# A change to a kernel

A Trainium2 kernel in raw Bass. Each change is traced through the code before it is run; then its result is given, and at the end why.

## The inputs

From the reference program:

~~~python
D_MODEL = 1024
BATCH = 1
SEQ = 512
DEPTH = 1
CHUNK = 64
POOL_WIDTH = D_MODEL // 2
POOL_GROUPS = 4
POOL_GROUP_DIM = POOL_WIDTH // POOL_GROUPS
POOL_WINDOWS = (2, 4, 8, 16)
CONV_WIDTH = D_MODEL // 2
CONV_K = 31
D_FF = 4 * D_MODEL
IN_COLS = POOL_WIDTH + 2 * CONV_WIDTH + 2 * D_MODEL
EPS = 1e-6
NSA_HEADS = 8
NSA_KV_GROUPS = 2
NSA_HPG = NSA_HEADS // NSA_KV_GROUPS
NSA_HEAD_DIM = 64
N_NSA_BRANCH = 3
CMP_LEN = 32
CMP_STRIDE = 16
CMP_HIDDEN = 128
SLC_LEN = 64
SLC_TOPK = 16
WINDOW = 512
Q_BLOCK = 128
FORCE_SCORE = 1.0e4
GLA_HEADS = 4
GLA_DK = 64
GLA_DV = 128
GLA_GATE_RANK = 16
GLA_GATE_TAU = 16.0
GLA_CHUNK = 64
ROPE_THETA = 500000.0
ROPE_DIM = NSA_HEAD_DIM // 4
D_FF_2 = (8 * D_MODEL + 3 * 256 - 1) // (3 * 256) * 256
NEG_INF = -1e30
NSA_Q_COLS = NSA_HEADS * NSA_HEAD_DIM
NSA_KV_COLS = N_NSA_BRANCH * 2 * NSA_KV_GROUPS * NSA_HEAD_DIM
NSA_GATE_COLS = NSA_HEADS * N_NSA_BRANCH
GLA_QK_COLS = GLA_HEADS * GLA_DK
GLA_V_COLS = GLA_HEADS * GLA_DV
def setup_inputs(seed=0):
    out = dict(first_inputs(seed))
    for name, value in second_inputs(seed + 1).items():
        if name != "x":
            out[name + "_2"] = value
    return out
def setup_inputs(seed=0):
    import zlib
    import numpy as np
    out = dict(_drawn_inputs(seed))
    spreads = {}
    factors = {'conv_b': 2.851,
     'conv_ln_b': 5.95,
     'norm_mix_2': 6.48,
     'cmp_pe_k_2': 8.0,
     'cmp_pe_v_2': 38.038,
     'cmp_k_w1_2': 3.97,
     'cmp_k_w2_2': 4.038,
     'gla_gate_b_2': 5.708,
     'gla_norm_2': 8.0,
     'norm_ffn_2': 17.057}
    for name, (base, spread) in spreads.items():
        noise = np.random.default_rng([zlib.crc32(name.encode()), seed]).standard_normal(out[name].shape)
        drawn = base * np.exp(spread * noise) if base else spread * noise
        out[name] = jnp.asarray(drawn.astype(out[name].dtype))
    for name, factor in factors.items():
        out[name] = (out[name] * factor).astype(out[name].dtype)
    return out
~~~

## The kernel

This version passes the check below. Parts that the changes do not touch are left out, as marked.

~~~python
import numpy as np
import concourse.bass as bass
from concourse import mybir
from contextlib import ExitStack
P = 128
T = 512
D = 1024
KT = D // P
TT = T // P
POOL_G = 4
CONV_K = 31
CONV_C = 512
CC = CONV_C // P
EPS = 1e-6
SLAB = 256
HEADS, HD = 8, 64
# ... lines 17 to 22 left out
C2_Q, C2_KV, C2_GATE, C2_QG, C2_KG, C2_VG, C2_LR, C2_RG, C2_MG = 0, 512, 1280, 1304, 1560, 1816, 2328, 2344, 2856
# ... lines 24 to 36 left out
    def inc(self, ins):
        self.n += 1
        ins.then_inc(self.sem, 1)
    def wait(self, eng, back=0):
        eng.wait_ge(self.sem, self.n - back + self.extra)
    def enter(self, i, per):
        self.extra, self.start, self.per = i * per, self.n, per
    def leave(self, times):
        assert self.n - self.start == self.per, (self.n - self.start, self.per)
        self.n, self.extra = self.start + self.per * times, 0
# ... lines 47 to 57 left out
    for base in (0, HD):
# ... lines 59 to 78 left out
def build(nc, a, out):
    f32, f32r, bf16 = mybir.dt.float32, mybir.dt.float32r, mybir.dt.bfloat16
    ALU, ACT, AX = mybir.AluOpType, mybir.ActivationFunctionType, mybir.AxisListType
    ADD, SUB, MUL, MAX = ALU.add, ALU.subtract, ALU.mult, ALU.max
    def at(name, shape, dt, kb):
        return nc.alloc_sbuf_tensor_at(name, [P] + shape, dt, offset=16512 + int(kb * KB))
    def f(ap):
# ... lines 86 to 94 stand in the diff
    PV, CW = at("param_cols", [P], f32, CB + 2), at("conv_cols", [P], f32, CB + 2.5)
# ... lines 96 to 104 left out
    SB = 105
    SQ = [at(f"sq{i}", [T], f32, SB + 2 * i) for i in range(2)]
    HS = [at(f"h_now{i}", [T], f32, SB + 4 + 2 * i) for i in range(2)]
# ... lines 108 to 119 left out
    UP = [at(f"u_padded{i}", [16 + T], f32, R1 + (72.5, 84.5)[i]) for i in range(2)]
# ... lines 121 to 129 left out
    G = [nc.alloc_psum_tensor(f"gemm{i}", [P, T], f32) for i in range(4)]
    M = [nc.alloc_psum_tensor(f"misc{i}", [P, T], f32) for i in range(4)]
    ctx = ExitStack()
    sems = {}
    def S(name):
# ... lines 135 to 141 stand in the diff
            [("up0", 4, 2), ("up1", 4, 2), ("down0", 4, 2), ("up2", 4, 2), ("down1", 4, 2), ("up3", 4, 2),
# ... lines 143 to 145 left out
        PH[name] = (s_at, n, b_at, bps)
        s_at, b_at = s_at + n, b_at + n * bps
    N_SLABS = s_at
    BLOCKS_BEFORE = []
# ... lines 150 to 155 stand in the diff
        return evac[m % 4], m // 4 + 2 + i * (per // 4)
    def col(name, j=0, h=False):
        return PV[:, ROW0[name] + j:ROW0[name] + j + 1]
    def tiles(ap):
        return ap.rearrange("(k p) c -> p k c", p=P)
    w_in, w_po, w_co, w_o = (tiles(a[n][0]) for n in ("w_in", "w_pool_out", "w_conv_out", "w_o"))
    w_up, w_down = tiles(a["w_up"][0]), tiles(a["w_down"][0])
    ds = bass.ds
    block = ctx.enter_context(nc.Block())
    CONST_DMAS = 5
    ONEB, GTH, GATES = at("one", [1], f32, CB + 8), at("gate_tanh_small", [TT, 24], f32, CB + 8.125), at("gates", [TT, 24], f32, CB + 8.5)
# ... lines 167 to 183 left out
    QR, QT = at("q_raw", [4, T], f32, R1 + 66), at("q_rope", [4, T], f32, R1 + 32)
    KR, VT = at("k_rope", [2, T], f32, R1 + 74), at("v_tokens", [2, TT, P], f32, R1 + 78)
    RAWC = at("kv_cmp_raw", [2, T], f32, R1 + 82)
    COS, SIN = at("cos", [T], f32, SB + 8), at("sin", [T], f32, R1 + 86)
    OBHI, OBLO = at("ob_hi", [4, T], f32r, R1 + 40), at("ob_lo", [4, T], f32r, R1 + 48)
# ... lines 189 to 205 left out
    FS = at("o_factor", [HEADS], f32, R1 + 86.875)
    OAHI, OALO = at("oa_hi", [4, T], f32r, R1 + 66), at("oa_lo", [4, T], f32r, R1 + 32)
    FG = [at(f"ffn_now{i}", [T], f32, R1 + 82 + 2 * i) for i in range(2)]
    OTK = at("out_tokens", [TT, D], f32, R1)
    read = [S(f"misc_read{i}") for i in range(4)]
    H2, F2 = 7 * KT, 4 * KT
    @block.sync
# ... lines 213 to 244 stand in the diff
            if ch:
                run(f"down{ch - 1}", w_down, k0=KT * (ch - 1))
# ... lines 247 to 277 stand in the diff
        gate_up("fup2", 2048)
        run("fdown1", w_d, k0=KT)
# ... lines 280 to 284 left out
        sp.wait_ge(S("stored"), 16 * KT)
# ... lines 286 to 313 stand in the diff
            for k in range(KT):
                pe.wait_ge(S("hhi_ready"), hi_base + k + 1)
                for b in range(blocks):
                    for w in (WHI, WLO):
                        nc.tensor.matmul(G[(m + b) % 4][:], w[par][:, k, P * b:P * b + P], HHI[:, k, :],
                                         start=k == 0 and w is WHI, stop=False)
            for b in range(blocks):
                for k in range(KT):
                    pe.wait_ge(S("hlo_ready"), lo_base + k + 1)
                    mm = nc.tensor.matmul(G[(m + b) % 4][:], WHI[par][:, k, P * b:P * b + P], HLO[:, k, :],
# ... lines 324 to 343 stand in the diff
                    pe.wait_ge(ready_sem, base + k + 1)
                x = src[:, k, :] if src is not None else SQ[k % 2][:]
# ... lines 346 to 376 left out
        def half_depth(name, j, hi, lo):
            s0, _, b0, _ = PH[name]
            pe.wait_ge(S("lo_done"), s0 + j + 1)
            for b in range(4):
                m = b0 + 4 * j + b
# ... lines 382 to 388 stand in the diff
        pe.wait_ge(S("conv_done"), CC)
        mean_of_tiles(512, CC, M[0], None, 0, S("ln_mean"), src=CV)
# ... lines 391 to 409 left out
        misc = [Count(x) for x in read]
# ... lines 411 to 416 left out
# ... lines 417 to 423 stand in the diff
# ... lines 424 to 445 left out
        def level(l):
# ... lines 447 to 450 left out
            for hd in range(GLA_H):
                bank, pp = take(hd), GLA_DK * (hd % 2)
# ... lines 453 to 456 left out
        def half(j, b):
            s = s0 + j
# ... lines 459 to 465 stand in the diff
# ... lines 466 to 533 left out
        bank = take(0)
# ... lines 535 to 538 left out
        bank = take(1)
# ... lines 540 to 556 left out
        for t in range(TT):
            bank = take(t // 2) if t % 2 == 0 else bank
# ... lines 559 to 562 left out
        for t in range(TT):
            if t % 2 == 0:
                misc[t // 2].wait(pe)
            bank = take((2 + t) % 4)
# ... lines 567 to 569 left out
        sM, _, mM, _ = PH["merge_a"]
# ... lines 571 to 583 stand in the diff
        def scores(step, g):
            t, q = step // 4, step % 4
            bank, w = take(g), t * P
# ... lines 587 to 591 left out
        def transpose_probs(step, g):
            t, q = step // 4, step % 4
            misc[g].wait(pe)
            bank = take(2)
# ... lines 596 to 598 left out
        def values(i, step, g):
            t, q = step // 4, step % 4
# ... lines 601 to 613 stand in the diff
            gate_matmuls(i, 0, 12)
            done = [12 + 72 * n // (8 * TT) for n in range(8 * TT + 1)]
            for step in range(4 * TT):
# ... lines 617 to 626 left out
# ... lines 627 to 634 stand in the diff
            for t in range(TT):
                mm = nc.tensor.transpose(bank[:, t * P:(t + 1) * P], OA[:, t, k * P:(k + 1) * P], IDENT[:])
            mm.then_inc(S("oa_T"), 1)
# ... lines 638 to 651 stand in the diff
        run("fup0", h(HHI), h(HLO), new_h=(5 * KT, H2 + 2 * KT))
        run("fup1", h(HHI), h(HLO))
# ... lines 654 to 658 left out
        for k in range(KT):
# ... lines 660 to 662 left out
            bank = M[k % 4]
# ... lines 664 to 667 left out
    def _(act):
        for dst, src in [(IDENT[:], a["c_ident"]), (ROWS_T[0:N_ROWS, :], a["rows"]),
                         (CROWS_T[0:CONV_K * CC, :], a["conv_w"][0].rearrange("k (c p) -> (k c) p", p=P))]:
            act.dma_start(dst, src).then_inc(S("rows_loaded"), 16)
        for dst, src in [(RECIP[:], a["c_recip"].rearrange("p (g n) -> p g n", n=16)),
# ... lines 673 to 675 left out
# ... lines 676 to 687 stand in the diff
# ... lines 688 to 695 left out
        def h_hi(base):
            for k in range(KT):
                act.wait_ge(S("hs_ready"), base + k + 1)
                nc.scalar.activation(HHI[:, k, :], HN[:, k, :], ACT.Copy).then_inc(S("hhi_ready"), 1)
        def run(name, evacuate, lo_slab=0, slabs=None):
# ... lines 701 to 711 stand in the diff
# ... lines 712 to 715 left out
        root.inc(nc.scalar.activation(ROOT4[:], SUM4[:], ACT.Sqrt, scale=1.0 / D, bias=EPSB[:]))
# ... lines 717 to 736 stand in the diff
                if g >= 2:
                    act.wait_ge(S("pooled_ready"), g - 1)
# ... lines 739 to 765 stand in the diff
# ... lines 766 to 768 left out
            if c >= 1:
                act.wait_ge(S("silu_ready"), c)
# ... lines 771 to 791 stand in the diff
                nc.scalar.activation(Y[:, j + 4 * i, :], G[m % 4][:], ACT.Copy).then_inc(S("y_ready"), 1)
# ... lines 793 to 832 left out
# ... lines 833 to 843 stand in the diff
            copy_out(m0 + 1 + j, QG[:, j, :], scale=GLA_DK ** -0.5)
# ... lines 845 to 964 left out
        sM, _, mM, _ = PH["merge_a"]
# ... lines 966 to 972 stand in the diff
                A_(GT[:, bl + 4 * i, :], G[m % 4][:], ACT.Tanh, scale=0.5).then_inc(evac[m % 4], 1)
            for step in range(4 * TT):
                t, q = step // 4, step % 4
                w = (t + 1) * P
                for g in range(2):
                    act.wait_ge(S("neg_ready"), 2 * step + g + 1 + 32 * i)
                    act.wait_ge(S("probs_T_full"), 2 * step + 1 + g + 32 * i)
# ... lines 980 to 986 stand in the diff
            A_(KNOW[:], KR[:, 1, :], ACT.Copy).then_inc(S("keys_moved"), 1)
            a_out(3)
# ... lines 989 to 995 stand in the diff
                act.wait_ge(S("sq_added"), base + max(j, 1) + 4 * i)
                A_(SQ[j % 2][:], XT[:, j + 4 * i, :], ACT.Square).then_inc(S("ysq_ready"), 1)
# ... lines 998 to 1000 left out
# ... lines 1001 to 1011 stand in the diff
# ... lines 1012 to 1019 left out
# ... lines 1020 to 1029 stand in the diff
            A_(OTK[:, :, k * P:(k + 1) * P], M[k % 4][:].rearrange("p (t d) -> p t d", d=P), ACT.Copy).then_inc(S("out_ready"), 1)
    @block.vector
    def _(dve):
        V = nc.vector
        V.memset(EPSB[:], EPS).then_inc(S("eps_ready"), 1)
        for n in (128, 512):
            V.memset(INV[n][:], 1.0 / n)
# ... lines 1037 to 1045 stand in the diff
            dve.wait_ge(S("root_ready"), root_at)
# ... lines 1047 to 1050 left out
        def h_lo(base, gain, hi_base=None):
# ... lines 1052 to 1067 left out
        def run(name, evacuate, lo_slab=0, slabs=None):
# ... lines 1069 to 1079 stand in the diff
        for k in range(4, KT):
# ... lines 1081 to 1084 left out
        step.inc(V.reciprocal(ROOT4[:], ROOT4[:]))
# ... lines 1086 to 1092 stand in the diff
        dve.wait_ge(S("cols_ready"), 2)
        for k in range(4):
# ... lines 1095 to 1101 stand in the diff
        V.tensor_copy(CMPMB[:], CMPM32[:]).then_inc(S("masks_ready"), 1)
        tap_at, taps_done = [0] * CC, [0] * CC
        def weave(n, *channels):
            while n and any(taps_done[c] < CONV_K for c in channels):
                for c in channels:
# ... lines 1107 to 1113 left out
                    else:
                        dve.wait_ge(S("vector_step"), tap_at[c])
                        ins = V.scalar_tensor_tensor(y, x, w, y, MUL, ADD)
# ... lines 1117 to 1126 left out
        def pooled(g):
# ... lines 1128 to 1134 left out
            V.tensor_tensor(PLD[:, g, 0:16], TMP16[:], u[:, 16:32], SUB).then_inc(S("pooled_ready"), 1)
# ... lines 1136 to 1178 stand in the diff
            gt = GT[:, k + KT * side, :]
# ... lines 1180 to 1186 stand in the diff
        for c in range(CC):
            step.inc(V.tensor_tensor(CV[:, c, :], CV[:, c, :], RSTD[:], MUL))
# ... lines 1189 to 1199 left out
                gated("pool_out", 5 + c // 2, 0)
# ... lines 1201 to 1207 stand in the diff
        for k in range(KT):
# ... lines 1209 to 1224 stand in the diff
                            gt = GT[:, k + 4 * i + KT * side, :]
                            V.scalar_tensor_tensor(gt, gt, 1.0, G[m % 4][:], ADD, MUL).then_inc(evac[m % 4], 1)
# ... lines 1227 to 1262 left out
        invert(6, (S("y_scaled"), 2 * KT))
# ... lines 1264 to 1273 stand in the diff
        dve.wait_ge(S("masks_small"), 1)
# ... lines 1275 to 1408 left out
        for t in range(TT):
            dve.wait_ge(S("cmp_out_full"), t + 1)
# ... lines 1411 to 1418 stand in the diff
                step.inc(V.reduce_max(NM[q % 2][:, g:g + 1], M[g][:, 0:(s // 4 + 1) * P], AX.X))
# ... lines 1420 to 1423 left out
            for s in range(4 * TT):
# ... lines 1425 to 1431 left out
                    continue
# ... lines 1433 to 1447 stand in the diff
            x = XT[:, j + 4 * i, :]
            V.tensor_tensor(x, x, G[m % 4][:], ADD).then_inc(evac[m % 4], 1)
# ... lines 1450 to 1452 left out
# ... lines 1453 to 1463 stand in the diff
                            V.scalar_tensor_tensor(HS[b][:], SQ[b][:], 1.0, G[m % 4][:], ADD, MUL).then_inc(evac[m % 4], 1)
# ... lines 1465 to 1477 left out
# ... lines 1478 to 1487 stand in the diff
                dve.wait_ge(S("out_T"), k - 1)
            V.scalar_tensor_tensor(HS[k % 2][:], XT[:, k, :], col("norm_final_2", k), RSTD[:], MUL, MUL).then_inc(S("hs_ready"), 1)
    @block.gpsimd
    def _(pool):
        Q = nc.gpsimd
        Q.memset(VP[:, :, 0:30], 0.0).then_inc(S("pads_ready"), 1)
        gstep = Count(S("gpsimd_step"))
        def window_sum(g):
            pool.wait_ge(*evac_at(2 * CC + g))
            src = UP[g % 2]
            for l in range(g + 1):
                sh, lo = 1 << l, (2 << l) - 1
# ... lines 1500 to 1504 left out
                ins = Q.tensor_tensor(dst[:, lo:16 + T], src[:, lo:16 + T], src[:, lo - sh:16 + T - sh], ADD)
# ... lines 1506 to 1509 left out
                src = dst
        pool.wait_ge(S("hlo_ready"), KT)
        for i in range(2):
            Q.memset(UP[i][:, 0:16], 0.0).then_inc(S("pads_ready"), 1)
        for g in range(POOL_G):
# ... lines 1515 to 1521 stand in the diff
                    pool.wait_ge(*evac_at(m - 1, i, 8))
                    pool.wait_ge(S("hlo_ready"), lo_base + k - 1 + 4 * i)
                    Q.tensor_tensor(HS[k % 2][:], GT[:, k + 4 * i, :], GT[:, KT + k + 4 * i, :], ADD).then_inc(S("merged_ready"), 1)
# ... lines 1525 to 1529 left out
            Q.tensor_tensor(HS[k % 2][:], GT[:, k, :], GT[:, KT + k, :], ADD).then_inc(S("merged_ready"), 1)
# ... lines 1531 to 1537 left out
        b0 = PH["wo"][2]
# ... lines 1539 to 1576 left out
# ... lines 1577 to 1589 stand in the diff
# ... lines 1590 to 1609 left out
~~~

## The check

Each version is built for the chip and then run in the instruction-level simulator with its race detector on. The run must end, and the outputs must be finite and agree with the reference within bounds. A version can fail by a data race, a semaphore race, a deadlock, NaN or inf, wrong values, a read of memory that it has not written, or a refusal by the build. The simulator fills memory that was never written with NaN and refuses most reads of bytes that still belong to an earlier tile.

## Change 1, to the kernel above

~~~diff
--- before.py
+++ after.py
@@ -86,9 +86,10 @@
         return ap.bitcast(f32)
     XT = at("x_T", [KT, T], f32, 0)
     HHI, HLO = at("h_hi", [KT, T], f32r, 16), at("h_lo", [KT, T], f32r, 32)
-    RAW = [at(f"w_raw{i}", [KT, SLAB], f32, 48 + 8 * i) for i in range(2)]
-    WHI = [at(f"w_hi{i}", [KT, SLAB], f32r, 64 + 8 * i) for i in range(2)]
-    WLO = [at(f"w_lo{i}", [KT, SLAB], f32r, 80 + 8 * i) for i in range(2)]
+    RING = 3
+    RAW = [at(f"w_raw{i}", [KT, SLAB], f32, 48 + 8 * i) for i in range(RING)]
+    WLO = [at(f"w_lo{i}", [KT, SLAB], f32r, 48 + 8 * i) for i in range(RING)]
+    WHI = [at(f"w_hi{i}", [KT, SLAB], f32r, 72 + 8 * i) for i in range(RING)]
     CB = 96
     IDENT = at("ident", [P], f32, CB)
     INV = {n: at(f"inv{n}", [P], f32, CB + 0.5 * (1 + j)) for j, n in enumerate((1024, 512, 128))}
@@ -135,7 +136,7 @@
         if name not in sems:
             sems[name] = ctx.enter_context(nc.semaphore(name))
         return sems[name]
-    raw_ready = [S("raw_ready0"), S("raw_ready1")]
+    raw_ready = [S(f"raw_ready{i}") for i in range(RING)]
     evac = [S(f"evacuated{i}") for i in range(4)]
     PH, s_at, b_at = {}, 0, 0
     for name, n, bps in [("in", 14, 2), ("pool_out", 2, 4), ("conv_out", 2, 4), ("wo", 4, 2)] + \
@@ -150,6 +151,9 @@
     for s0, n, b0, bps in PH.values():
         BLOCKS_BEFORE += [b0 + j * bps for j in range(n)]
     BLOCKS_BEFORE.append(b_at)
+    PIECES = [4 if PH["nsa"][0] + 3 <= s < PH["nsa"][0] + 5 else 2 for s in range(N_SLABS)]
+    def raw_full(s):
+        return raw_ready[s % RING], 16 * sum(PIECES[s % RING:s + 1:RING])
     def wide(t):
         return t[:].rearrange("p k c -> p (k c)").rearrange("p (k c) -> p k c", c=2 * SLAB)
     def evac_at(m, i=0, per=0):
@@ -213,32 +217,32 @@
     def _(sp):
         for t in range(TT):
             sp.dma_start(XTOK[:, t, :], a["x"][0, t * P:(t + 1) * P, :]).then_inc(S(f"x_loaded{t}"), 16)
-        def load(s, par, pieces, first=False):
-            if not first:
-                sp.wait_ge(S("lo_done"), s - 1)
+        def load(s, pieces):
+            assert len(pieces) == PIECES[s]
+            if s >= RING:
+                sp.wait_ge(S("block_full"), BLOCKS_BEFORE[s - RING + 1])
             for dst, src in pieces:
-                sp.dma_start(dst, src).then_inc(raw_ready[par], 16)
-        def halves(par, w, k0, c0, kts=KT):
-            h = kts // 2
-            return [(RAW[par][:, 0:h, :], w[:, k0:k0 + h, ds(c0, SLAB)]),
-                    (RAW[par][:, h:kts, :], w[:, k0 + h:k0 + kts, ds(c0, SLAB)])]
+                sp.dma_start(dst, src).then_inc(raw_ready[s % RING], 16)
+        def halves(s, w, k0, c0, kts=KT):
+            h, raw = kts // 2, RAW[s % RING]
+            return [(raw[:, 0:h, :], w[:, k0:k0 + h, c0:c0 + SLAB]),
+                    (raw[:, h:kts, :], w[:, k0 + h:k0 + kts, c0:c0 + SLAB])]
         def run(name, w, k0=0, c0=0, kts=KT):
             s0, n = PH[name][0:2]
-            with sp.Fori(0, n // 2) as i:
-                for j in range(2):
-                    load(s0 + j + 2 * i, (s0 + j) % 2, halves((s0 + j) % 2, w, k0, c0 + SLAB * j + 2 * SLAB * i, kts))
+            for j in range(n):
+                load(s0 + j, halves(s0 + j, w, k0, c0 + SLAB * j, kts))
         for c in range(CC):
-            par = c % 2
-            load(c, par, [(RAW[par][:, :, 0:P], w_in[:, :, 512 + c * P:512 + (c + 1) * P]),
-                          (RAW[par][:, :, P:SLAB], w_in[:, :, 1024 + c * P:1024 + (c + 1) * P])], first=c < 2)
-        for j in range(2):
-            load(4 + j, j, halves(j, w_in, 0, SLAB * j))
-        with sp.Fori(0, 4) as i:
-            for j in range(2):
-                load(6 + j + 2 * i, j, halves(j, w_in, 0, 1536 + SLAB * j + 2 * SLAB * i))
+            raw = RAW[c % RING]
+            load(c, [(raw[:, :, 0:P], w_in[:, :, 512 + c * P:512 + (c + 1) * P]),
+                     (raw[:, :, P:SLAB], w_in[:, :, 1024 + c * P:1024 + (c + 1) * P])])
+        for j in range(2):
+            load(4 + j, halves(4 + j, w_in, 0, SLAB * j))
+        for j in range(8):
+            load(6 + j, halves(6 + j, w_in, 0, 1536 + SLAB * j))
         for name, w in (("pool_out", w_po), ("conv_out", w_co)):
             for j in range(2):
-                load(PH[name][0] + j, j, [(wide(RAW[j])[:, k:k + 2, :], w[:, k:k + 2, 2 * SLAB * j:2 * SLAB * (j + 1)]) for k in (0, 2)])
+                s = PH[name][0] + j
+                load(s, [(wide(RAW[s % RING])[:, k:k + 2, :], w[:, k:k + 2, 2 * SLAB * j:2 * SLAB * (j + 1)]) for k in (0, 2)])
         run("wo", w_o)
         for ch in range(4):
             run(f"up{ch}", w_up, c0=1024 * ch)
@@ -247,31 +251,32 @@
         run("down3", w_down, k0=KT * 3)
         w_2 = tiles(a["w_in_2"][0])
         s0 = PH["small"][0]
-        load(s0, 0, [(RAW[0][:, :, 0:32], w_2[:, :, C2_LR:C2_LR + 32]),
-                     (RAW[0][:, :, 32:P], w_2[:, :, C2_GATE:C2_GATE + 96])])
+        raw = RAW[s0 % RING]
+        load(s0, [(raw[:, :, 0:32], w_2[:, :, C2_LR:C2_LR + 32]),
+                  (raw[:, :, 32:P], w_2[:, :, C2_GATE:C2_GATE + 96])])
         for j, c0 in enumerate((C2_QG, C2_KG, C2_VG, C2_VG + SLAB, C2_RG, C2_RG + SLAB,
                                 C2_KV, C2_KV + SLAB, C2_KV + 2 * SLAB)):
-            load(s0 + 1 + j, (1 + j) % 2, halves((1 + j) % 2, w_2, 0, c0))
-        for j in range(2):
-            par = j % 2
-            load(s0 + 10 + j, par, [(RAW[par][:, :, :].rearrange("p k (b g d) -> p k b g d", b=2, g=2)[:, :, b, g, :],
-                                     w_2[:, :, g * 4 * HD + (2 * j + b) * HD:g * 4 * HD + (2 * j + b + 1) * HD])
-                                    for b in range(2) for g in range(2)])
+            load(s0 + 1 + j, halves(s0 + 1 + j, w_2, 0, c0))
+        for j in range(2):
+            raw = RAW[(s0 + 10 + j) % RING]
+            load(s0 + 10 + j, [(raw[:, :, :].rearrange("p k (b g d) -> p k b g d", b=2, g=2)[:, :, b, g, :],
+                                w_2[:, :, g * 4 * HD + (2 * j + b) * HD:g * 4 * HD + (2 * j + b + 1) * HD])
+                               for b in range(2) for g in range(2)])
         run("merge_b", w_2, c0=C2_MG + D)
         run("merge_a", w_2, c0=C2_MG)
         w_ua, w_ub = tiles(a["w_up_nsa_2"][0]), tiles(a["w_up_gla_2"][0])
         s0 = PH["branch2"][0]
-        with sp.Fori(0, 2) as i:
-            for j in range(2):
-                load(s0 + j + 2 * i, j, [(RAW[j][:, 0:4, :], w_ua[:, :, ds(SLAB * j + 2 * SLAB * i, SLAB)]),
-                                         (RAW[j][:, 4:8, :], w_ub[:, :, ds(SLAB * j + 2 * SLAB * i, SLAB)])])
+        for j in range(4):
+            raw = RAW[(s0 + j) % RING]
+            load(s0 + j, [(raw[:, 0:4, :], w_ua[:, :, SLAB * j:SLAB * (j + 1)]),
+                          (raw[:, 4:8, :], w_ub[:, :, SLAB * j:SLAB * (j + 1)])])
         run("wout", tiles(a["w_out_2"][0]))
         w_g, w_u, w_d = (tiles(a[n][0]) for n in ("w_ffn_gate_2", "w_ffn_up_2", "w_ffn_down_2"))
         def gate_up(name, c0):
             s0, n = PH[name][0:2]
-            with sp.Fori(0, n // 2) as i:
+            for i in range(n // 2):
                 for j, w in enumerate((w_g, w_u)):
-                    load(s0 + j + 2 * i, (s0 + j) % 2, halves((s0 + j) % 2, w, 0, c0 + SLAB * i))
+                    load(s0 + j + 2 * i, halves(s0 + j + 2 * i, w, 0, c0 + SLAB * i))
         gate_up("fup0", 0)
         gate_up("fup1", 1024)
         run("fdown0", w_d)
@@ -286,28 +291,27 @@
     @block.tensor
     def _(pe):
         squares = Count(S("sq_used"))
-        def gemm(bank, free, par, kts, col0, hi, lo, ready=None):
-            pe.wait_ge(*free)
-            first = True
+        def gemm(s, m, kts, col0, hi, lo, ready=None):
+            pe.wait_ge(evac[m % 4], m // 4 + 1)
+            bank, first = G[m % 4], True
             for n, kt in enumerate(kts):
                 if ready:
                     ready(n)
                 for w, x in ((WHI, hi), (WHI, lo), (WLO, hi)):
                     last = n == len(kts) - 1 and w is WLO
-                    mm = nc.tensor.matmul(bank[:], w[par][:, kt, col0:col0 + P], x(n), start=first, stop=last)
+                    mm = nc.tensor.matmul(bank[:], w[s % RING][:, kt, col0:col0 + P], x(n), start=first, stop=last)
                     first = False
             mm.then_inc(S("block_full"), 1)
-        def slab(s, par, m, i, per, hi, lo, kts=range(KT), ready=None, blocks=2):
+        def slab(s, hi, lo, kts=range(KT), ready=None):
             pe.wait_ge(S("lo_done"), s + 1)
-            for b in range(blocks):
-                gemm(G[(m + b) % 4], (evac[(m + b) % 4], (m + b) // 4 + 1 + i * (per // 4)), par, kts, P * b, hi, lo,
-                     ready if b == 0 else None)
+            for b in range(2):
+                gemm(s, BLOCKS_BEFORE[s] + b, kts, P * b, hi, lo, ready if b == 0 else None)
         def h(t):
             return lambda n: t[:, n, :]
         def h_ready(base):
             return lambda n: pe.wait_ge(S("hlo_ready"), base + n + 1)
         def first_slab(s, blocks, hi_base, lo_base):
-            par, m = s % 2, BLOCKS_BEFORE[s]
+            par, m = s % RING, BLOCKS_BEFORE[s]
             pe.wait_ge(S("lo_done"), s + 1)
             for b in range(blocks):
                 pe.wait_ge(evac[(m + b) % 4], (m + b) // 4 + 1)
@@ -324,20 +328,13 @@
                                           start=False, stop=k == KT - 1)
                 mm.then_inc(S("block_full"), 1)
         def run(name, hi, lo, kts=range(KT), ready=None, lo_slab=0, slabs=None, new_h=None):
-            s0, n, b0, bps = PH[name]
+            s0, n, _, _ = PH[name]
             n = slabs or n
-            s0, b0 = s0 + lo_slab, b0 + lo_slab * bps
-            if new_h:
-                first_slab(s0, 2, *new_h)
-                slab(s0 + 1, (s0 + 1) % 2, b0 + bps, 0, 0, hi, lo, kts)
-                s0, b0, n = s0 + 2, b0 + 2 * bps, n - 2
-            if n == 2:
-                for j in range(2):
-                    slab(s0 + j, (s0 + j) % 2, b0 + j * bps, 0, 0, hi, lo, kts, ready)
-                return
-            with pe.Fori(0, n // 2) as i:
-                for j in range(2):
-                    slab(s0 + j + 2 * i, (s0 + j) % 2, b0 + j * bps, i, 2 * bps, hi, lo, kts, ready)
+            for s in range(s0 + lo_slab, s0 + lo_slab + n):
+                if new_h and s == s0 + lo_slab:
+                    first_slab(s, 2, *new_h)
+                else:
+                    slab(s, hi, lo, kts, ready)
         def mean_of_tiles(width, count, bank, ready_sem, base, done_sem, src=None):
             for k in range(count):
                 if ready_sem:
@@ -382,7 +379,7 @@
                 pe.wait_ge(evac[m % 4], m // 4 + 1)
                 for k in range(4):
                     for n, (w, x) in enumerate(((WHI, hi), (WHI, lo), (WLO, hi))):
-                        mm = nc.tensor.matmul(G[m % 4][:], wide(w[j])[:, k, P * b:P * b + P], x[:, k, :],
+                        mm = nc.tensor.matmul(G[m % 4][:], wide(w[(s0 + j) % RING])[:, k, P * b:P * b + P], x[:, k, :],
                                               start=k == 0 and n == 0, stop=k == 3 and n == 2)
                 mm.then_inc(S("block_full"), 1)
         pe.wait_ge(S("pool_lo_ready"), POOL_G)
@@ -417,7 +414,7 @@
         s0, _, m0, _ = PH["small"]
         def plain(j):
             s = s0 + j
-            slab(s, s % 2, BLOCKS_BEFORE[s], 0, 0, h(HHI), h(HLO))
+            slab(s, h(HHI), h(HLO))
         first_slab(s0, 1, 3 * KT, hlo)
         plain(1)
         pe.wait_ge(*evac_at(m0))
@@ -459,7 +456,7 @@
             m = BLOCKS_BEFORE[s] + b
             if b == 0:
                 pe.wait_ge(S("lo_done"), s + 1)
-            gemm(G[m % 4], (evac[m % 4], m // 4 + 1), s % 2, range(KT), P * b, h(HHI), h(HLO))
+            gemm(s, m, range(KT), P * b, h(HHI), h(HLO))
         def v_branch(i):
             pe.wait_ge(*evac_at(BLOCKS_BEFORE[s0 + 7] + 3 + 2 * i))
             to_tokens(VS[i], take(0), "vb_T")
@@ -571,13 +568,13 @@
         def gate_matmuls(i, first, count):
             for x in range(first, first + count):
                 bl, kt, n = x // 24, x % 24 // 3, x % 3
-                m = mM + bl
+                m, s = mM + bl + 4 * i, sM + bl // 2 + 2 * i
                 if x % 48 == 0:
-                    pe.wait_ge(S("lo_done"), sM + bl // 2 + 1 + 2 * i)
+                    pe.wait_ge(S("lo_done"), s + 1)
                 if x % 24 == 0:
-                    pe.wait_ge(evac[m % 4], m // 4 + 1 + i)
+                    pe.wait_ge(evac[m % 4], m // 4 + 1)
                 w, y = ((WHI, HHI), (WHI, HLO), (WLO, HHI))[n]
-                mm = nc.tensor.matmul(G[m % 4][:], w[bl // 2][:, kt, P * (bl % 2):P * (bl % 2) + P], y[:, kt, :],
+                mm = nc.tensor.matmul(G[m % 4][:], w[s % RING][:, kt, P * (bl % 2):P * (bl % 2) + P], y[:, kt, :],
                                       start=x % 24 == 0, stop=x % 24 == 23)
                 if x % 24 == 23:
                     mm.then_inc(S("block_full"), 1)
@@ -601,13 +598,10 @@
             hd = 4 * g + q
             for kb in range(t + 1):
                 mm = nc.tensor.matmul(M[3][:, hd * HD:(hd + 1) * HD], PT[g][:, kb * P:(kb + 1) * P],
-                                      VT[:, ds(i, 1), kb, g * 64:g * 64 + 64][:, 0, :], start=kb == 0, stop=kb == t)
+                                      VT[:, i, kb, g * 64:g * 64 + 64], start=kb == 0, stop=kb == t)
             mm.then_inc(S("pv_done"), 1)
         pe.wait_ge(S("ropes_ready"), 6)
-        with pe.Fori(0, 2) as i:
-            per = (16, 16, 32, 4)
-            for b in range(4):
-                misc[b].enter(i, per[b])
+        for i in range(2):
             pe.wait_ge(S("keys_moved"), i + 1)
             for g in range(2):
                 scores(0, g)
@@ -627,8 +621,6 @@
                 misc[2].wait(pe)
                 values(i, step, 1)
             gate_matmuls(i, 84, 12)
-            for b in range(4):
-                misc[b].leave(2)
         pe.wait_ge(S("oa_added"), 2 * TT + 1)
         for k in range(4):
             bank = take(k)
@@ -638,14 +630,11 @@
         s0, _, b0, _ = PH["branch2"]
         for k in range(4):
             misc[k].wait(pe)
-        with pe.Fori(0, 2) as i:
-            for j in range(2):
-                pe.wait_ge(S("lo_done"), s0 + j + 1 + 2 * i)
-                for b in range(4):
-                    hi, lo = ((OAHI, OALO), (OBHI, OBLO))[b % 2]
-                    m = b0 + 4 * j + b
-                    gemm(G[m % 4], (evac[m % 4], m // 4 + 1 + 2 * i), j, range(4 * (b % 2), 4 * (b % 2) + 4),
-                         P * (b // 2), h(hi), h(lo))
+        for j in range(4):
+            pe.wait_ge(S("lo_done"), s0 + j + 1)
+            for b in range(4):
+                hi, lo = ((OAHI, OALO), (OBHI, OBLO))[b % 2]
+                gemm(s0 + j, b0 + 4 * j + b, range(4 * (b % 2), 4 * (b % 2) + 4), P * (b // 2), h(hi), h(lo))
         run("wout", h(HHI), h(HLO), ready=h_ready(H2 + KT))
         mean_of_sum(2, (S("ysq_ready"), 2 * KT))
         fbase = H2 + 3 * KT
@@ -676,12 +665,10 @@
             act.dma_start(dst, src).then_inc(S("consts_loaded"), 16)
         act.dma_start(POOLW[:], a["pool_w"][0].rearrange("g c d -> c g d")).then_inc(S("pool_w_loaded"), 16)
         root = Count(S("root_ready"))
-        def split_hi(s, par, i=0, kts=KT):
-            act.wait_ge(raw_ready[par], 32 * (s // 2 + 1 + i) + (32 if s >= PH["nsa"][0] + 3 else 0))
-            if s >= 2:
-                per = BLOCKS_BEFORE[s] - BLOCKS_BEFORE[s - 1]
-                act.wait_ge(S("block_full"), BLOCKS_BEFORE[s - 1] + 2 * per * i)
-            nc.scalar.activation(WHI[par][:, 0:kts, :], RAW[par][:, 0:kts, :], ACT.Copy).then_inc(S("hi_done"), 1)
+        def split_hi(s):
+            if s < N_SLABS:
+                act.wait_ge(*raw_full(s))
+                nc.scalar.activation(WHI[s % RING][:], RAW[s % RING][:], ACT.Copy).then_inc(S("hi_done"), 1)
         def full(m, i=0, per=0):
             act.wait_ge(S("block_full"), m + 1 + i * per)
         def squares(used, x_base):
@@ -701,11 +688,12 @@
             s0, n, b0, bps = PH[name]
             n = slabs or n
             s0, b0 = s0 + lo_slab, b0 + lo_slab * bps
-            with act.Fori(0, n // 2) as i:
+            for i in range(n // 2):
                 for j in range(2):
-                    split_hi(s0 + j + 1, (s0 + j + 1) % 2, i)
                     for b in range(bps):
                         evacuate(bps * j + b, b0 + bps * j + b, i)
+                        if b == 0:
+                            split_hi(s0 + 2 * i + j + 2)
         act.wait_ge(S("eps_ready"), 1)
         for t in range(TT):
             act.wait_ge(S(f"x_loaded{t}"), 16)
@@ -717,20 +705,20 @@
         for k in range(4):
             act.wait_ge(S("x_transposed"), k + 1)
             nc.scalar.activation(XT[:, k, :], G[k][:], ACT.Copy).then_inc(evac[k], 1)
-        split_hi(0, 0)
+        split_hi(0)
         h_hi(0)
         def merge_gate(j, m, i):
             full(m, i, 4)
             nc.scalar.activation(GT[:, j + (m - j - 12) + 4 * i, :], G[m % 4][:], ACT.Tanh, scale=0.5).then_inc(evac[m % 4], 1)
         for c in range(CC):
-            split_hi(c + 1, (c + 1) % 2)
+            split_hi(c + 1)
             m = 2 * c + 1
             full(m)
             if c >= 2:
                 act.wait_ge(*evac_at(m - 5))
             nc.scalar.activation(SG[c % 2][:], G[m % 4][:], ACT.Tanh, scale=0.5).then_inc(evac[m % 4], 1)
         for j in range(2):
-            split_hi(CC + j + 1, (CC + j + 1) % 2)
+            split_hi(CC + j + 1)
             for b in range(2):
                 g, m = 2 * j + b, 2 * (CC + j) + b
                 full(m)
@@ -739,27 +727,27 @@
                 elif g == 0:
                     act.wait_ge(S("pads_ready"), 3)
                 nc.scalar.activation(UP[g % 2][:, 16:16 + T], G[m % 4][:], ACT.Copy).then_inc(evac[m % 4], 1)
+        split_hi(7)
         run("in", merge_gate, lo_slab=6, slabs=4)
         def last_gates(s):
             for m in (2 * s, 2 * s + 1):
                 full(m)
                 nc.scalar.activation(GT[:, m - 12, :], G[m % 4][:], ACT.Tanh, scale=0.5).then_inc(evac[m % 4], 1)
-        split_hi(11, 1)
         last_gates(10)
-        split_hi(12, 0)
+        split_hi(12)
         last_gates(11)
         for g in range(POOL_G):
             act.wait_ge(S("mixed"), g + 1)
             nc.scalar.activation(PHI[:, g, :], M[g][:], ACT.Copy, scale=col("pool_scale", g)).then_inc(S("pool_hi_ready"), 1)
-        split_hi(13, 1)
+        split_hi(13)
         last_gates(12)
-        split_hi(14, 0)
+        split_hi(14)
         last_gates(13)
-        split_hi(15, 1)
+        split_hi(15)
         for c in range(CC):
             act.wait_ge(S("centred"), c + 1)
             nc.scalar.activation(PLD[:, c, :], CV[:, c, :], ACT.Square).then_inc(S("lsq_ready"), 1)
-        split_hi(16, 0)
+        split_hi(16)
         take_root(M[1], S("ln_var"), 1)
         for c in range(CC):
             act.wait_ge(S("ln_ready"), c + 1)
@@ -771,21 +759,12 @@
                 nc.scalar.activation(CHI[:, c - 1, :], CV[:, c - 1, :], ACT.Copy, scale=0.5).then_inc(S("chi_ready"), 1)
         act.wait_ge(S("silu_ready"), CC)
         nc.scalar.activation(CHI[:, CC - 1, :], CV[:, CC - 1, :], ACT.Copy, scale=0.5).then_inc(S("chi_ready"), 1)
-        split_hi(17, 1)
-        def merged_hi(name, base, scale):
-            s0, n, b0, bps = PH[name]
-            with act.Fori(0, n // 2) as i:
-                for j in range(2):
-                    split_hi(s0 + j + 1, (s0 + j + 1) % 2, i)
-                    for q in range(2):
-                        k = 2 * j + q
-                        act.wait_ge(S("merged_ready"), base + k + 1 + 4 * i)
-                        nc.scalar.activation(HHI[:, k + 4 * i, :], HS[k % 2][:], ACT.Copy, scale=scale).then_inc(S("hhi_ready"), 1)
+        split_hi(17)
         for k in range(KT):
             act.wait_ge(S("merged_ready"), k + 1)
             nc.scalar.activation(HHI[:, k, :], HS[k % 2][:], ACT.Copy, scale=0.5).then_inc(S("hhi_ready"), 1)
-            if k == 3:
-                split_hi(18, 0)
+            if k in (3, 6):
+                split_hi(18 + k // 6)
         def copy_square(name):
             def evacuate(j, m, i):
                 full(m, i, 4)
@@ -833,11 +812,10 @@
         s0, _, m0, _ = PH["small"]
         A_, same = nc.scalar.activation, Count(S("scalar_step"))
         def split(j):
-            split_hi(s0 + j, (s0 + j) % 2)
+            split_hi(s0 + j)
         def copy_out(m, dst, func=ACT.Copy, **kw):
             full(m)
             A_(dst, G[m % 4][:], func, **kw).then_inc(evac[m % 4], 1)
-        split(1)
         copy_out(m0, SMALL[:])
         split(2)
         for j in range(2):
@@ -966,7 +944,7 @@
         act.wait_ge(S("ropes_ready"), 2)
         act.wait_ge(S("windows_a"), 4)
         A_(KNOW[:], KR[:, 0, :], ACT.Copy).then_inc(S("keys_moved"), 1)
-        with act.Fori(0, 2) as i:
+        for i in range(2):
             def a_out(bl):
                 m = mM + bl
                 full(m, i, 4)
@@ -980,7 +958,7 @@
                     A_(PB[q % 2][:, g, 0:w], M[g][:, 0:w], ACT.Exp, bias=NG[q % 2][:, g:g + 1],
                        accum_out=SUM[t % 2][:, 4 * g + q:4 * g + q + 1]).then_inc(read[g], 1)
                 if q == 0 and t % 2 == 0:
-                    split_hi(sM + t // 2 + 1, (sM + t // 2 + 1) % 2, i)
+                    split_hi(sM + t // 2 + 1 + 2 * i)
                 if q == 2 and t:
                     a_out(t - 1)
             act.wait_ge(S("keys_moved"), 1 + i)
@@ -989,7 +967,13 @@
         for k in range(4):
             act.wait_ge(S("oa_T"), k + 1)
             A_(OAHI[:, k, :], M[k][:], ACT.Copy).then_inc(S("oa_hi_ready"), 1)
-        merged_hi("branch2", KT, 0.5)
+        s0 = PH["branch2"][0]
+        split_hi(s0 + 1)
+        for k in range(KT):
+            act.wait_ge(S("merged_ready"), KT + k + 1)
+            A_(HHI[:, k, :], HS[k % 2][:], ACT.Copy, scale=0.5).then_inc(S("hhi_ready"), 1)
+            if k % 2 == 0:
+                split_hi(s0 + k // 2 + 2)
         def x_square(base):
             def evacuate(j, m, i):
                 act.wait_ge(*evac_at(m, i, 4))
@@ -1001,11 +985,12 @@
         h_hi(3 * KT)
         def gate_up(name, ch):
             s0, n, b0, _ = PH[name]
-            with act.Fori(0, n // 2) as i:
+            for i in range(n // 2):
                 for j in range(2):
-                    split_hi(s0 + j + 1, (s0 + j + 1) % 2, i)
                     for b in range(2):
                         m = b0 + 2 * j + b
+                        if b == 1:
+                            split_hi(s0 + 2 * i + j + 2)
                         if j == 0:
                             full(m, i, 4)
                             A_(SQ[b][:], G[m % 4][:], ACT.Tanh, scale=0.5).then_inc(S("ffn_tanh"), 1)
@@ -1020,10 +1005,10 @@
         s0, _, b0, _ = PH["fdown2"]
         last = x_square(3 * KT)
         for j in range(4):
-            if j < 3:
-                split_hi(s0 + j + 1, (s0 + j + 1) % 2)
             for b in range(2):
                 last(2 * j + b, b0 + 2 * j + b, 0)
+                if b == 0:
+                    split_hi(s0 + j + 2)
         take_root(M[0], S("mean_ready"), 7)
         for k in range(KT):
             act.wait_ge(S("out_T"), k + 1)
@@ -1037,9 +1022,10 @@
         V.memset(INV[1024][:], 1.0 / 1024).then_inc(S("inv_ready"), 1)
         rstd = Count(S("rstd_ready"))
         step = Count(S("vector_step"))
-        def split_lo(s, par, i=0, kts=KT):
-            dve.wait_ge(S("hi_done"), s + 1 + 2 * i)
-            V.tensor_tensor(WLO[par][:, 0:kts, :], RAW[par][:, 0:kts, :], f(WHI[par][:, 0:kts, :]), SUB).then_inc(S("lo_done"), 1)
+        def split_lo(s):
+            if s < N_SLABS:
+                dve.wait_ge(S("hi_done"), s + 1)
+                V.tensor_tensor(WLO[s % RING][:], RAW[s % RING][:], f(WHI[s % RING][:]), SUB).then_inc(S("lo_done"), 1)
         def full(m, i=0, per=0):
             dve.wait_ge(S("block_full"), m + 1 + i * per)
         def invert(root_at, used=None):
@@ -1069,11 +1055,12 @@
             s0, n, b0, bps = PH[name]
             n = slabs or n
             s0, b0 = s0 + lo_slab, b0 + lo_slab * bps
-            with dve.Fori(0, n // 2) as i:
+            for i in range(n // 2):
                 for j in range(2):
-                    split_lo(s0 + j + 1, (s0 + j + 1) % 2, i)
                     for b in range(bps):
                         evacuate(bps * j + b, b0 + bps * j + b, i)
+                        if b == 0:
+                            split_lo(s0 + 2 * i + j + 2)
         dve.wait_ge(S("rows_transposed"), 2)
         V.tensor_copy(PV[:, 0:N_ROWS], M[1][:, 0:N_ROWS]).then_inc(S("cols_ready"), 1)
         V.tensor_scalar(CW[:, 0:CONV_K * CC], M[2][:, 0:CONV_K * CC], 0.5, None, MUL).then_inc(S("cols_ready"), 1)
@@ -1086,7 +1073,7 @@
         step.wait(dve)
         V.scalar_tensor_tensor(DIAG[:], IDENT[:].unsqueeze(1).broadcast_to([P, TT, P]), float(D),
                                ROOT4[:].unsqueeze(2).broadcast_to([P, TT, P]), MUL, MUL).then_inc(S("diagonals_ready"), 1)
-        split_lo(0, 0)
+        split_lo(0)
         dve.wait_ge(S("mean_ready"), 1)
         rstd.inc(V.tensor_copy(RSTD[:], M[0][:]))
         rstd.wait(dve)
@@ -1095,7 +1082,7 @@
             dve.wait_ge(evac[k], 1)
         dve.wait_ge(S("x_upper"), 4)
         h_lo(0, "norm_mix_pre")
-        split_lo(1, 1)
+        split_lo(1)
         dve.wait_ge(S("consts_loaded"), CONST_DMAS * 16)
         V.tensor_copy(IDENTB[:], IDENT[:])
         V.tensor_copy(CAUSB[:], CAUS32[:])
@@ -1136,43 +1123,43 @@
         dve.wait_ge(S("pads_ready"), 3)
         glu(0)
         weave(2, 0)
-        split_lo(2, 0)
+        split_lo(2)
         weave(7, 0)
         glu(1)
         weave(2, 0, 1)
-        split_lo(3, 1)
+        split_lo(3)
         weave(10, 0, 1)
         glu(2)
         weave(2, 0, 1)
-        split_lo(4, 0)
+        split_lo(4)
         weave(10, 0, 1)
         glu(3)
         weave(2, 0, 1)
-        split_lo(5, 1)
+        split_lo(5)
         weave(10, 0, 1)
         pooled(0)
-        split_lo(6, 0)
+        split_lo(6)
         weave(4, 0, 1)
         pooled(1)
         weave(4, 0, 1)
-        split_lo(7, 1)
+        split_lo(7)
         pooled(2)
         weave(6, 1, 2)
         pooled(3)
-        split_lo(8, 0)
+        split_lo(8)
         for s in range(9, 14):
             weave(11, 1, 2, 3)
-            split_lo(s, s % 2)
+            split_lo(s)
         weave(CC * CONV_K, 1, 2, 3)
         for g in range(POOL_G):
             dve.wait_ge(S("pool_hi_ready"), g + 1)
             V.scalar_tensor_tensor(PLO[:, g, :], M[g][:], col("pool_scale", g), f(PHI[:, g, :]), MUL, SUB).then_inc(S("pool_lo_ready"), 1)
-        split_lo(14, 0)
+        split_lo(14)
         dve.wait_ge(S("conv_done"), CC)
         dve.wait_ge(S("ln_mean"), 1)
         for c in range(CC):
             V.tensor_tensor(CV[:, c, :], CV[:, c, :], M[0][:], SUB).then_inc(S("centred"), 1)
-        split_lo(15, 1)
+        split_lo(15)
         def gated(name, k, side):
             m = PH[name][2] + k
             full(m)
@@ -1180,7 +1167,7 @@
             V.scalar_tensor_tensor(gt, gt, 1.0, G[m % 4][:], ADD, MUL).then_inc(evac[m % 4], 1)
         for k in range(4):
             gated("pool_out", k, 0)
-        split_lo(16, 0)
+        split_lo(16)
         invert(2, (S("hs_ready"), KT))
         dve.wait_ge(S("centred"), CC)
         dve.wait_ge(S("lsq_ready"), CC)
@@ -1201,7 +1188,7 @@
         dve.wait_ge(S("chi_ready"), CC)
         V.scalar_tensor_tensor(CLO[:, CC - 1, :], CV[:, CC - 1, :], 0.5, f(CHI[:, CC - 1, :]), MUL, SUB).then_inc(S("clo_ready"), 1)
         gated("pool_out", 7, 0)
-        split_lo(17, 1)
+        split_lo(17)
         def merged_lo(k):
             dve.wait_ge(S("hhi_ready"), KT + k + 1)
             V.scalar_tensor_tensor(HLO[:, k, :], HS[k % 2][:], 0.5, f(HHI[:, k, :]), MUL, SUB).then_inc(S("hlo_ready"), 1)
@@ -1209,16 +1196,17 @@
             gated("conv_out", k, 1)
             if k:
                 merged_lo(k - 1)
-            if k == 4:
-                split_lo(18, 0)
+            if k in (4, 6):
+                split_lo(18 + k // 6)
         merged_lo(KT - 1)
         def merge(name, hi_base, scale):
             s0, n, b0, bps = PH[name]
-            with dve.Fori(0, n // 2) as i:
+            for i in range(n // 2):
                 for j in range(2):
-                    split_lo(s0 + j + 1, (s0 + j + 1) % 2, i)
                     for q in range(2):
                         k = 2 * j + q
+                        if q:
+                            split_lo(s0 + 2 * i + j + 2)
                         for side in range(2):
                             m = b0 + 4 * j + 2 * q + side
                             full(m, i, 8)
@@ -1264,10 +1252,9 @@
         h_lo(7 * KT, "norm_mix_2", 3 * KT)
         s0, _, m0, _ = PH["small"]
         def split(j):
-            split_lo(s0 + j, (s0 + j) % 2)
+            split_lo(s0 + j)
         def chunks(ap, n=P):
             return ap.rearrange("p (c n) -> p c n", n=n)
-        split(1)
         split(2)
         dve.wait_ge(read[1], 1)
         V.tensor_scalar(GATES[:], GTH[:], 0.5, 0.5, MUL, ADD).then_inc(S("gates_ready"), 1)
@@ -1411,8 +1398,7 @@
             b = (2 + t) % 4
             V.tensor_tensor(chunks(OA[:, t, :], HD), chunks(M[b][:], HD),
                             FC[:, 8 * t:8 * t + 8].unsqueeze(2).broadcast_to([P, HEADS, HD]), MUL).then_inc(read[b], 1)
-        with dve.Fori(0, 2) as i:
-            step.enter(i, 2 * 16 + 2 * TT)
+        for i in range(2):
             def row_max(s, g):
                 q = s % 4
                 dve.wait_ge(S("scores_full"), 2 * s + g + 1 + 32 * i)
@@ -1433,15 +1419,16 @@
                 dve.wait_ge(S("pv_done"), 8 * (t + 1) + 32 * i)
                 step.inc(V.reciprocal(FS[:], SUM[t % 2][:]))
                 step.wait(dve)
-                step.inc(V.tensor_tensor(FS[:], FS[:], GATES[:, t, ds(1 + i, HEADS, step=3)], MUL))
+                step.inc(V.tensor_tensor(FS[:], FS[:], GATES[:, t, 1 + i:24:3], MUL))
                 step.wait(dve)
                 dve.wait_ge(S("oa_added"), t + 1 + 4 * i)
                 V.tensor_tensor(chunks(OTMP[:], HD), chunks(M[3][:], HD),
                                 FS[:].unsqueeze(2).broadcast_to([P, HEADS, HD]), MUL).then_inc(read[3], 1)
-            step.leave(2)
         for k in range(4):
             dve.wait_ge(S("oa_hi_ready"), k + 1)
             V.tensor_tensor(OALO[:, k, :], M[k][:], f(OAHI[:, k, :]), SUB).then_inc(read[k], 1)
+        dve.wait_ge(S("lo_done"), PH["branch2"][0] + 1)
+        split_lo(PH["branch2"][0] + 1)
         merge("branch2", 4 * KT, 0.5)
         def add_to_x(j, m, i):
             full(m, i, 4)
@@ -1453,11 +1440,12 @@
         fbase = H2 + 3 * KT
         def gate_up(name, ch):
             s0, n, b0, _ = PH[name]
-            with dve.Fori(0, n // 2) as i:
+            for i in range(n // 2):
                 for j in range(2):
-                    split_lo(s0 + j + 1, (s0 + j + 1) % 2, i)
                     for b in range(2):
                         m = b0 + 2 * j + b
+                        if b == 1:
+                            split_lo(s0 + 2 * i + j + 2)
                         if j == 0:
                             dve.wait_ge(S("ffn_tanh"), KT * ch + b + 1 + 2 * i)
                             dve.wait_ge(*evac_at(m - 2, i, 4))
@@ -1478,10 +1466,10 @@
         run("fdown1", add_to_x)
         s0, _, b0, _ = PH["fdown2"]
         for j in range(4):
-            if j < 3:
-                split_lo(s0 + j + 1, (s0 + j + 1) % 2)
             for b in range(2):
                 add_to_x(2 * j + b, b0 + 2 * j + b, 0)
+                if b == 0:
+                    split_lo(s0 + j + 2)
         invert(8, (S("hs_ready"), 4 * KT))
         for k in range(KT):
             if k >= 2:
@@ -1515,7 +1503,7 @@
             window_sum(g)
         def merge_sum(name, base, lo_base):
             s0, n, b0, bps = PH[name]
-            with pool.Fori(0, n // 2) as i:
+            for i in range(n // 2):
                 for k in range(4):
                     m = b0 + 2 * k + 1
                     pool.wait_ge(*evac_at(m, i, 8))
@@ -1577,13 +1565,13 @@
         Q.memset(VBD[:], 0.0).then_inc(S("blocks_zero"), 1)
         Q.memset(OTMP[:], 0.0).then_inc(S("oa_added"), 1)
         sM = PH["merge_a"][0]
-        with pool.Fori(0, 2) as i:
+        for i in range(2):
             for t in range(TT):
                 if t % 2 == 0:
-                    s = sM + t // 2 + 1
-                    pool.wait_ge(S("hi_done"), s + 1 + 2 * i)
-                    pool.wait_ge(S("lo_done"), s + 2 * i)
-                    Q.tensor_tensor(WLO[s % 2][:], RAW[s % 2][:], f(WHI[s % 2][:]), SUB).then_inc(S("lo_done"), 1)
+                    s = sM + t // 2 + 1 + 2 * i
+                    pool.wait_ge(S("hi_done"), s + 1)
+                    pool.wait_ge(S("lo_done"), s)
+                    Q.tensor_tensor(WLO[s % RING][:], RAW[s % RING][:], f(WHI[s % RING][:]), SUB).then_inc(S("lo_done"), 1)
                 pool.wait_ge(read[3], 17 + t + 1 + 4 * i)
                 Q.tensor_tensor(OA[:, t, :], OA[:, t, :], OTMP[:], ADD).then_inc(S("oa_added"), 1)
         merge_sum("branch2", KT, H2 + KT)
~~~

### Trace

1. Hunks in order.
- Buffers: RAW and WLO become three slots each, both at 48+8i; WHI becomes three slots at 72+8i.
- `raw_ready` becomes three semaphores; `PIECES` and `raw_full` are new.
- SP: loads are unrolled and wait on `block_full` instead of `lo_done`.
- PE: `gemm`, `slab`, `first_slab` and `run` index by `s % RING`; the attention and branch2 loops are unrolled; the `VT` and `misc` bookkeeping changes.
- ACT: `split_hi(s)` drops its `block_full` wait; splits move two slabs ahead in `run`, `gate_up`, branch2 and fdown2; `split(1)` goes.
- DVE: the same moves for `split_lo`, plus an explicit branch2 split; the GATES slice changes; `step.enter/leave` go.
- Pool: loops unrolled, `s % RING`.

2. Space. A slot is KT*SLAB*4 = 8*256*4 = 8192 bytes. RAW and WLO cover 48 to 72 KiB, and WHI covers 72 to 96. `CB = 96` is unchanged, so the region does not grow. Whether a left-out early buffer lies on 64 to 72, which slab 2 now fills without a wait, is not visible.

3. Can the in-place low split corrupt itself? `V.tensor_tensor(WLO[s % RING][:], RAW[s % RING][:], f(WHI[s % RING][:]), SUB)` writes exactly the bytes of its first input, in the same order. The Trainium skill's VectorE page warns of partial overlap in two-port modes; it gives `tensor_tensor` no such mode, and this overlap is exact. The pool form is also element for element. ACT must have finished reading RAW: `dve.wait_ge(S("hi_done"), s + 1)` covers that, and Pool has the same wait.

4. Slot reuse. Load s waits for `BLOCKS_BEFORE[s - RING + 1]`, meaning all blocks of slab s-3. For s=3 that is BLOCKS_BEFORE[1] = 2: both blocks of slab 0. The last matmul reading WLO and WHI of slab 0 is inside those blocks, and the Trainium skill's TensorE page says matmuls complete in program order. ACT's write to WHI[0] for slab 3 follows `raw_full(3)`, hence the DMA, hence the same `block_full`. The removed WHI wait is therefore implied. DVE's read of WHI precedes `lo_done`, on which PE waited. The chain closes.

5. Can `raw_full` be met by a later or partial load? Slab 0 waits 32 on sem 0, slab 3 waits 64, slab 6 waits 96. Slab 3 is loaded only after slab 0 was consumed, so one load at a time is open per semaphore and the full sum is awaited. Both DMAs in a pair must land. The four-piece loads are s0+10 and s0+11. `copy_out(m0 + 1 + j, QG...)` puts slab s0+1 at block m0+1, so "small" is one single-block slab. The old constant added 32 from nsa+3, for one four-piece slab of each parity, which agrees with `PIECES` if nsa is s0+7. The builder's `assert len(pieces) == PIECES[s]` guards it; the phase list lines are left out.

6. Is each slab split once and in order on ACT? 0; then 1 to 4; then 5, 6; then 7; `run("in", lo_slab=6, slabs=4)` gives 8, 9, 10, 11; then 12 to 17; then `18 + k // 6` gives 18 at k=3 and 19 at k=6. "wo" starts at 18, and `run` then gives 20 to 23, two of them in up0. Each following `run` continues by two. down3's last two trips give small 0 and small 1, which matches the removal of `split(1)`.

7. The same on DVE: 0, 1, then 2 to 8, 9 to 13, 14, 15, 16, 17, 18 at k=4, 19 at k=6. DVE at k=6 waits for ACT's split 19 after ACT k=6. That needs `merged_ready` 7, which needs `gated("conv_out", 6, 1)`, already issued, and older low halves. No cycle.

8. Does running two ahead block? In `run`, ACT splits s+2 after evacuating block 0 of slab s. That split needs slab s-1 complete, and an evacuation waiting for s's block 0 already implies it. Where a left-out callback does not wait, ACT stalls only until slab s-1 finishes and the load of slab s+2 behind it has landed. PE already has the low split of s-1 by then. The callbacks' remaining waits are left out in part.

9. The small and merge_b region: the ACT and DVE calls are left out. `split(j)` still takes j, and explicit calls would carry through to sM. If merge_b used `run` there, it would begin at its slab 2 and skip slab 1; `half(j, b)` indicates per-block scheduling on PE, but the printed lines neither confirm nor refute the calls. This remains a residual doubt.

10. merge_a. ACT splits `sM + t // 2 + 1 + 2 * i`: sM+1, sM+2, sM+3, sM+4, the last being branch2's first. Pool waits `lo_done >= s` and then increments, in that order. `gate_matmuls` at i=1 uses m = mM+4+bl with m//4+1, which equals the old m//4 + 1 + i. The `misc` and `step` counters now grow naturally, where `leave(2)` used to multiply.

11. branch2. DVE waits `lo_done >= s0+1`, which is Pool's last split, before its own split of s0+1, so increments are ordered. ACT gives s0+1, then at k = 0, 2, 4, 6 gives s0+2 to s0+5. DVE at q=1 gives s0+2 after gating k=0. ACT's k=0 needs only `merged_ready` for k=0. At k=2, split s0+3 needs slab s0 full; merged k=2 comes from slab s0+1, so it is. At k=6, s0+5 needs s0+2 full, and k=6 is in s0+3. No cycle.

12. gate_up. ACT and DVE both split s+2 between b=0 and b=1. For the gate slab, ACT has `full` of its first block, so slab s-1 is complete. DVE waits `hi_done` after its b=0 work, which needs only ACT's b=0. fdown1 gives fdown2 slabs 0 and 1; fdown2 gives 2 and 3, and `if s < N_SLABS` drops the rest.

13. Remaining operands. `GATES[:, t, 1 + i:24:3]` gives 1,4..22 and 2,5..23, eight each. `VT[:, i, kb, ...]` is the old slice. `wide(RAW)` pieces cover all 2048 columns. small's first slab fills 128 of 256 columns; `split_hi` reads the rest as finite low parts of slab s-3, ordered by step 4, and its single block does not use them.

14. Forecast. No printed line gives a fault. The riskiest new access is the DMA into a RAW slot that holds live WLO; `sp.wait_ge(S("block_full"), BLOCKS_BEFORE[s - RING + 1])` closes it. What is left is the unseen merge_b splits and early aliases. A pass is the likeliest result, with deadlock the next risk.

Verdict before the run: it passes the check (chance of passing: 80 in 100).

### Result

The version read memory that it had not written, or went out of bounds.

~~~text
RuntimeError: Attempt to read data for sbuf tensor w_raw0_52 (id: 9) accessed memory that's potentially conflicting with
  - w_lo0_55 (line 84, 
~~~

## Trying a fix

The message refuses a read through `w_raw0` of bytes that conflict with `w_lo0`; it is cut after "line 84", the line of `at`. Change 1 places RAW[i] and WLO[i] both at 48 + 8 * i. Loads normally rewrite all 256 columns, but the two pieces of small's first slab fill only 0:32 and 32:P. Columns P:SLAB therefore still hold the low part of the slab three earlier, and `split_hi` reads the whole of RAW. Step 13 noticed this read but took it for harmless. That the slot is 0 rests on the partly printed phase list, so this slab is the likely reader. `first_slab(s0, 1, ...)` multiplies only columns 0:P, so a repair can keep both splits to the loaded columns. The printed pieces of the other slabs cover their slots.

~~~diff
--- before.py
+++ after.py
@@ -155,4 +155,6 @@
     def raw_full(s):
         return raw_ready[s % RING], 16 * sum(PIECES[s % RING:s + 1:RING])
+    def loaded(t, s):
+        return t[s % RING][:, :, 0:P if s == PH["small"][0] else SLAB]
     def wide(t):
         return t[:].rearrange("p k c -> p (k c)").rearrange("p (k c) -> p k c", c=2 * SLAB)
@@ -669,5 +671,5 @@
             if s < N_SLABS:
                 act.wait_ge(*raw_full(s))
-                nc.scalar.activation(WHI[s % RING][:], RAW[s % RING][:], ACT.Copy).then_inc(S("hi_done"), 1)
+                nc.scalar.activation(loaded(WHI, s), loaded(RAW, s), ACT.Copy).then_inc(S("hi_done"), 1)
         def full(m, i=0, per=0):
             act.wait_ge(S("block_full"), m + 1 + i * per)
@@ -1026,5 +1028,5 @@
             if s < N_SLABS:
                 dve.wait_ge(S("hi_done"), s + 1)
-                V.tensor_tensor(WLO[s % RING][:], RAW[s % RING][:], f(WHI[s % RING][:]), SUB).then_inc(S("lo_done"), 1)
+                V.tensor_tensor(loaded(WLO, s), loaded(RAW, s), f(loaded(WHI, s)), SUB).then_inc(S("lo_done"), 1)
         def full(m, i=0, per=0):
             dve.wait_ge(S("block_full"), m + 1 + i * per)
~~~

Both splits of small's first slab now touch only the 128 columns that its DMAs write, and its single block reads only those. No semaphore count and no buffer changes. The next load of the slot rewrites all its columns. The main risk is that the check also refuses the in-place low split, whose input and output are different tensors on the same bytes. The unseen splits before merge_a could also hide a second fault. Chance of passing: 68 in 100.

The patched version read memory that it had not written, or went out of bounds.

~~~text
RuntimeError: Attempt to read data for sbuf tensor w_raw1_53 (id: 10) accessed memory that's potentially conflicting with
  - w_lo1_56 (line 84, 
~~~

### A second try, on top of the first

The first fault is gone; the same slip, which the first patch missed at a second place, now shows in slot 1. Its claim about the other slabs' pieces was wrong. The message refuses a read through `w_raw1` of bytes of `w_lo1`, and is cut after the line of `at`. D_FF_2 is (8192 + 767) // 768 * 256 = 2816, or 22 k-tiles. fdown0 and fdown1 take 8 each, so 6 remain for fdown2, whose load on a left-out line likely passes `kts` 6. On the likely phase list small is slab 54, branch2 74, wout 78 and fup0 82, then 8, 8, 4, 6 and 4 slabs bring fdown2 to 112, and 112 % 3 is 1. Tiles 6 and 7 keep old low parts, which `split_hi` reads. The split must stop at tile 6.

~~~diff
--- before.py
+++ after.py
@@ -156,5 +156,6 @@
         return raw_ready[s % RING], 16 * sum(PIECES[s % RING:s + 1:RING])
     def loaded(t, s):
-        return t[s % RING][:, :, 0:P if s == PH["small"][0] else SLAB]
+        kts = 6 if PH["fdown2"][0] <= s < N_SLABS else KT
+        return t[s % RING][:, 0:kts, 0:P if s == PH["small"][0] else SLAB]
     def wide(t):
         return t[:].rearrange("p k c -> p (k c)").rearrange("p (k c) -> p k c", c=2 * SLAB)
~~~

The splits of fdown2's slabs now stop at the last tile that its load fills, and its matmuls must already use those 6 alone, since the version before the change gave right values. Semaphore counts and space stay the same. The slot number agrees with the recount, and fdown2 is likely the last phase, so few slabs can hide another partial load. What remains is the race check and the end of the run. Chance of passing: 88 in 100.

The patched version passed the check.

The pass shows that the partial reads in "small" and fdown2 were the remaining objections; it was not run on a chip. The patch cures the fault for the check and gives up neither the three-slot ring nor any overlap. The second try says "Its claim about the other slabs' pieces was wrong", but that claim covered "The printed pieces" alone, and fdown2's load is left out. The slab numbers and `kts` 6 were guesses at left-out lines.

## Why change 1 failed

The deciding rule is the check's own: most reads of bytes that still belong to an earlier tile are refused, this one included, whether or not the values are used. Before the change, `RAW` had addresses of its own, so its unloaded part held older weights under the same name.

For "small", a chip should not be harmed: the stale bytes are ordered by `block_full`, and `first_slab(s0, 1, ...)` uses only columns 0 to 127. For fdown2 the lines with its load and its matmuls are left out; that the matmuls use six k-tiles alone is inferred from the right values before the change.

On a chip. Only the checker objects to this; by the code and the pages no harm to the result on a chip follows (not run).

The trace in hindsight. Step 13 met the first read and dismissed it: "`split_hi` reads the rest as finite low parts of slab s-3, ordered by step 4, and its single block does not use them." That settles values and order, but not the check's rule on bytes of another tile. Step 14's "No printed line gives a fault" is therefore false. The aliasing in the first hunk, beside the 128-column load, showed the conflict.

Step 12 passed over the same exposure in fdown2, although D_FF_2 in the inputs gives the last chunk six k-tiles, while both splits covered all eight. The second message names only slot 1; that this read raised it is inferred from the recount, and the pass with the splits of fdown2 cut to six tiles bears it out.

Step 9's doubt about merge_b is answered by the patched version, which passes with those calls unchanged. The ring order of steps 4 to 8 stands with it too.

To carry over. When two named buffers are made to share a slot, compare the extent of every load with the extent of every later read under that name: where the other name wrote last, a partial load leaves the rest of the bytes owned by it, and the check refuses most reads of them even if the values are never used.
